# A change to a kernel

A Trainium2 kernel in raw Bass. Each change is traced through the code before it is run; then its result is given, and at the end why.

## The inputs

From the reference program:

~~~python
D_MODEL = 2048
BATCH = 1
SEQ = 256
DEPTH = 2
CHUNK = 64
N_META = 16
ROPE_THETA = 500000.0
NORM_EPS = 1e-5
N_A_LAYERS = DEPTH // 2
N_B_LAYERS = DEPTH - N_A_LAYERS
A_HEADS = 8
A_HEAD_DIM = D_MODEL // (2 * A_HEADS)
A_ROT = A_HEAD_DIM // 4
A_QBLOCK = 128
B_HEAD_DIM = 64
B_Q_HEADS = D_MODEL // B_HEAD_DIM
B_KV_HEADS = 4
B_GROUP = B_Q_HEADS // B_KV_HEADS
B_ROT = B_HEAD_DIM // 4
WINDOW = 128
WINDOW_CHUNKS = WINDOW // CHUNK
DEPTH_2 = 1
Q_BLOCK = 128
SB_HEAD_DIM = 128
SB_WIDTH = D_MODEL // 4
SB_HEADS = SB_WIDTH // SB_HEAD_DIM
FOX_HEAD_DIM = 128
FOX_WIDTH = D_MODEL // 4
FOX_HEADS = FOX_WIDTH // FOX_HEAD_DIM
RWKV_HEAD_DIM = 64
RWKV_WIDTH = D_MODEL // 2
RWKV_HEADS = RWKV_WIDTH // RWKV_HEAD_DIM
DECAY_LORA = 64
AAA_LORA = 64
GATE_LORA = 160
RWKV_IN = 3 * RWKV_WIDTH + DECAY_LORA + AAA_LORA + GATE_LORA
N_BRANCHES = 3
N_IN = 3 * SB_WIDTH + 3 * FOX_WIDTH + FOX_HEADS + RWKV_IN + N_BRANCHES * D_MODEL
D_FF = 4 * D_MODEL
RMS_EPS = 1e-6
def setup_inputs(seed=0):
    out = dict(first_inputs(seed))
    for name, value in second_inputs(seed + 1).items():
        if name != "x":
            out[name + "_2"] = value
    return out
def setup_inputs(seed=0):
    import zlib
    import numpy as np
    out = dict(_drawn_inputs(seed))
    spreads = {}
    factors = {'a_lambda_k2': 3.162,
     'a_subln': 4.431,
     'kv_norm': 8.0,
     'b_norm': 8.0,
     'b_sinks': 8.0,
     'rwkv_k_k_2': 51.884,
     'rwkv_ln_w_2': 2.737,
     'rwkv_ln_b_2': 25.241}
    for name, (base, spread) in spreads.items():
        noise = np.random.default_rng([zlib.crc32(name.encode()), seed]).standard_normal(out[name].shape)
        drawn = base * np.exp(spread * noise) if base else spread * noise
        out[name] = jnp.asarray(drawn.astype(out[name].dtype))
    for name, factor in factors.items():
        out[name] = (out[name] * factor).astype(out[name].dtype)
    return out
~~~

## The kernel

This version passes the check below. Parts that the changes do not touch are left out, as marked.

~~~python
from contextlib import ExitStack
import concourse.bass as bass
import numpy as np
from concourse import mybir
ALU = mybir.AluOpType
ACT = mybir.ActivationFunctionType
F32 = mybir.dt.float32
F32R = mybir.dt.float32r
AX = mybir.AxisListType
D = 2048
SEQ = 256
META = 16
NT = SEQ + META
KT = D // 128
# ... lines 15 to 29 left out
TILES = [("a", 8 * HEADS_A), ("a_out", 16), ("kv", 4), ("b", 8 * GROUPS_B), ("b_out", 16), ("zz", 33),
         ("rounds", 64), ("gates", 10), ("bc", 8), ("mix_out", 16), ("mlp", 2 * FF_TILES)]
FIRST = {}
for _name, _n in TILES:
    FIRST[_name] = sum(n for _, n in TILES[:len(FIRST)])
N_TILES = sum(n for _, n in TILES)
def columns(sizes):
    at, n = {}, 0
    for name, size in sizes:
        at[name] = (n, n + size)
# ... lines 40 to 46 left out
C_AT, C_N = columns([("ident", 128), ("ones", 128), ("hones", 128), ("tri", 128), ("after", 128),
# ... lines 48 to 53 left out
        self.sem, self.per = sem, len(names)
# ... lines 55 to 57 left out
    def step(self, name):
        self.now += 1
        if self.at_[name] != self.now:
            raise ValueError(f"step {name} out of order, at {self.now}")
        self.now %= self.per
        return 1
    def at(self, name, i=0):
        return self.at_[name] + self.per * i
# ... lines 66 to 77 left out
def build(nc, w, x, params, consts, lora, rows, out, spill):
    with ExitStack() as ctx:
        def sb(name, shape, dtype=F32):
            return ctx.enter_context(nc.sbuf_tensor(name, shape, dtype))
# ... lines 82 to 88 left out
        hh, hl = sb("hh", [128, KT, NT], F32R), sb("hl", [128, KT, NT], F32R)
# ... lines 90 to 101 left out
        ps = ctx.enter_context(nc.psum_tensor("ps", [128, 8, 512], F32))
        def c(name, rows=128):
            a, b = C_AT[name]
            return C[0:rows, a:b]
        def p(name, k=0, rows=128):
            return P[0:rows, P_AT[name][0] + k:P_AT[name][0] + k + 1]
        def carve(sizes):
            got, at = {}, 0
            for name, *shape in sizes:
                n = int(np.prod(shape))
                v = arena[:, at:at + n]
                if len(shape) == 2:
                    v = v.rearrange("p (a b) -> p a b", a=shape[0])
# ... lines 115 to 120 left out
        hi_done, lo_done, tile_done = sem("hi_done"), sem("lo_done"), sem("tile_done")
# ... lines 122 to 125 left out
        def phase(name, **steps):
            return {e: Steps(sem(f"{name}_{e}"), s.split()) for e, s in steps.items()}
        def done(phase_name, t, i=0, per=0):
            return FIRST[phase_name] + t + 1 + per * i
        def round_weights(act, phase_name, t, i=0, per=0):
            m = FIRST[phase_name] + t
# ... lines 132 to 140 left out
        def tile(pe, phase_name, t, i, per, parts, n, m=128, ready=None, late=()):
            q = FIRST[phase_name] + t
            slot = q % 2
            pe.wait_ge(hi_done, q + 1 + per * i)
            for acc, rh, rl, kts in parts:
                for kt in kts:
                    if ready is not None and kt % ready.size == 0:
                        pe.wait_ge(ready.V.sem, ready.V.at(f"l{kt // ready.size}"))
                    if kt == 12:
                        for steps, count in late:
                            pe.wait_ge(steps.sem, count)
                    nc.tensor.matmul(acc[0:m, 0:n], wh[:, slot, kt, 0:m], rh[:, kt, 0:n],
                                     start=(kt == kts[0]), stop=False)
                    nc.tensor.matmul(acc[0:m, 0:n], wh[:, slot, kt, 0:m], rl[:, kt, 0:n],
                                     start=False, stop=False)
            for acc, rh, rl, kts in parts:
                for kt in kts:
                    if kt % 8 == 0:
                        pe.wait_ge(lo_done, 2 * q + kt // 8 + 1 + 2 * per * i)
# ... lines 160 to 166 stand in the diff
                pe.wait_ge(steps.sem, count)
            pe.wait_ge(hi_done, q + 1 + ahead)
            for j in range(4):
                for b, acc in enumerate(accs):
                    tokens = slice(128 * b, 128 * b + 128)
# ... lines 172 to 177 stand in the diff
                for b, acc in enumerate(accs):
                    tokens = slice(128 * b, 128 * b + 128)
                    ins = nc.tensor.matmul(acc, rh[:, 4 * k + j, tokens], low[:, j, :], start=False,
                                           stop=(k == 3 and j == 3))
            return ins
        ALL = range(KT)
        def opening(pe, phase_name, acc, rh, rl, n, split, t=0):
            q = FIRST[phase_name] + t
            pe.wait_ge(hi_done, q + 1)
            for kts in (range(12), range(12, KT)):
                for kt in kts:
                    if kt % split.size == 0:
                        pe.wait_ge(split.V.sem, split.V.at(f"l{kt // split.size}"))
                    nc.tensor.matmul(acc[:, 0:n], wh[:, q % 2, kt, :], rh[:, kt, 0:n], start=(kt == 0), stop=False)
                    nc.tensor.matmul(acc[:, 0:n], wh[:, q % 2, kt, :], rl[:, kt, 0:n], start=False, stop=False)
                for kt in kts:
                    if kt % 8 == 0:
                        pe.wait_ge(lo_done, 2 * q + kt // 8 + 1)
                    ins = nc.tensor.matmul(acc[:, 0:n], wl[:, q % 2, kt, :], rh[:, kt, 0:n], start=False,
                                           stop=(kt == 15))
            return ins
        def opening_two(pe, phase_name, accs, rh, rl, n, split):
            for kts in (range(12), range(12, KT)):
                for t, acc in enumerate(accs):
                    q = FIRST[phase_name] + t
                    pe.wait_ge(hi_done, q + 1)
                    for kt in kts:
                        if t == 0 and kt % split.size == 0:
                            pe.wait_ge(split.V.sem, split.V.at(f"l{kt // split.size}"))
                        nc.tensor.matmul(acc[:, 0:n], wh[:, q % 2, kt, :], rh[:, kt, 0:n], start=(kt == 0), stop=False)
                        nc.tensor.matmul(acc[:, 0:n], wh[:, q % 2, kt, :], rl[:, kt, 0:n], start=False, stop=False)
                    for kt in kts:
                        if kt % 8 == 0:
                            pe.wait_ge(lo_done, 2 * q + kt // 8 + 1)
                        ins = nc.tensor.matmul(acc[:, 0:n], wl[:, q % 2, kt, :], rh[:, kt, 0:n], start=False,
# ... lines 213 to 215 left out
        def opening_by_quarter(pe, phase_name, accs, rh, rl, n, split):
            first_ = FIRST[phase_name]
            def high(t, kts):
                for kt in kts:
                    nc.tensor.matmul(accs[t][:, 0:n], wh[:, (first_ + t) % 2, kt, :], rh[:, kt, 0:n], start=(kt == 0),
                                     stop=False)
                    nc.tensor.matmul(accs[t][:, 0:n], wh[:, (first_ + t) % 2, kt, :], rl[:, kt, 0:n], start=False,
                                     stop=False)
            def low(t, kts):
                q = first_ + t
                for kt in kts:
                    if kt % 8 == 0:
                        pe.wait_ge(lo_done, 2 * q + kt // 8 + 1)
                    ins = nc.tensor.matmul(accs[t][:, 0:n], wl[:, q % 2, kt, :], rh[:, kt, 0:n], start=False,
# ... lines 230 to 248 left out
        def part(pe, phase_name, t, k, acc, rh, rl, n):
            q = FIRST[phase_name] + t
            slot = q % 2
            if k == 0:
                pe.wait_ge(hi_done, q + 1)
            if k < 4:
                for kt in range(4 * k, 4 * k + 4):
                    nc.tensor.matmul(acc[:, 0:n], wh[:, slot, kt, :], rh[:, kt, 0:n], start=(kt == 0), stop=False)
                    ins = nc.tensor.matmul(acc[:, 0:n], wh[:, slot, kt, :], rl[:, kt, 0:n], start=False, stop=False)
            else:
                pe.wait_ge(lo_done, 2 * q + k - 3)
                for kt in range(8 * (k - 4), 8 * (k - 4) + 8):
                    ins = nc.tensor.matmul(acc[:, 0:n], wl[:, slot, kt, :], rh[:, kt, 0:n], start=False,
                                           stop=(kt == 15))
            return ins
# ... lines 264 to 267 left out
        def spin(bank, src, n):
            for _ in range(n):
                nc.tensor.matmul(ps[:, bank, 0:128], src, src, start=True, stop=True)
        class Split:
            size = 4
            def __init__(self, name, src, pair, n):
                self.src, self.pair, self.n = src, pair, n
                s = phase(name, a="h0 h1 h2 h3", v="l0 l1 l2 l3")
# ... lines 276 to 296 left out
        class Early:
            def __init__(self, name, gain, pair, n, ready, temps):
                self.gain, self.pair, self.n, self.ready = gain, pair, n, ready
                s = phase(name, a=" ".join(f"q{k} y{k} h{k}" for k in range(KT)),
                          v="l0 " + " ".join(f"s{k} l{k}" for k in range(1, KT)))
# ... lines 302 to 330 left out
        class Factor:
            def __init__(self, name, early, eps_col, at):
                self.early, self.eps_col, self.n = early, eps_col, early.n
                s = phase(name, t="sum all", a="root", v="var meta col")
# ... lines 335 to 362 left out
            def pe_all(self, eng):
                eng.wait_ge(self.V.sem, self.V.at("col"))
                for b, (cols, m) in enumerate(self.blocks):
                    ins = mm(self.out[:, cols], self.col[0:m, b:b + 1].to_broadcast([m, 128]),
                             c("ident", m)[:, 0:m])
                ins.then_inc(self.T.sem, self.T.step("all"))
        class TwoNorms:
            def __init__(self, name, gains, n, ready, temps):
                self.gains, self.n, self.ready = gains, n, ready
                s = phase(name, a=" ".join(f"q{k} y{k} h{k}" for k in range(KT)) + " root n0 n1 n2 n3",
                          v="gain l0 " + " ".join(f"s{k} l{k}" for k in range(1, KT))
                            + " v1 v2 col rs z0 m0 m1 l_0 m2 l_1 z1 m3 l_2 z2 l_3 " + " ".join(f"x{k}" for k in range(KT)),
# ... lines 375 to 415 left out
            def dve_col(self, eng):
                V = self.V
                eng.wait_ge(self.T.sem, self.T.at("sum"))
                nc.vector.tensor_scalar(self.col[:, 0:2], self.means[:, 0:2], 1e-5, None, ALU.add)\
                    .then_inc(V.sem, V.step("v1"))
                eng.wait_ge(V.sem, V.at("v1"))
# ... lines 422 to 431 left out
            def pe_all(self, eng):
                eng.wait_ge(self.V.sem, self.V.at("col"))
                for k in range(4):
                    ins = mm(self.running[:, 128 * k:128 * k + 128], self.col[:, k:k + 1].to_broadcast([128, 128]),
                             c("ident"))
# ... lines 437 to 439 left out
            def act_pair(self, eng, k):
                eng.wait_ge(self.V.sem, self.V.at(f"m{k}"))
                nc.scalar.activation(hh[:, 4 * k:4 * k + 4, 0:self.n], self.normed(k), ACT.Copy)\
                    .then_inc(self.A.sem, self.A.step(f"n{k}"))
            def dve_pair(self, eng):
                A, V, n = self.A, self.V, self.n
                r1, r = self.running[:, 0:n], self.running[:, n:2 * n]
                def land(t):
                    eng.wait_ge(tile_done, done("zz", t))
                    nc.vector.tensor_tensor(fz["z"][:, t, :], ps[:, 6 + t % 2, 0:n], self.rs, ALU.mult)\
                        .then_inc(V.sem, V.step(f"z{t}"))
# ... lines 451 to 456 left out
                def rest(k):
                    f = slice(4 * k, 4 * k + 4)
                    eng.wait_ge(A.sem, A.at(f"n{k}"))
                    nc.vector.tensor_tensor(hl[:, f, 0:n], self.normed(k), hh[:, f, 0:n].bitcast(F32), ALU.subtract)\
# ... lines 461 to 711 left out
        def attn_a_pe(pe):
# ... lines 713 to 717 left out
            for i in range(HEADS_A):
                for t in range(0 if i else 2, 7):
# ... lines 720 to 731 left out
                    elif t:
                        if t == 6:
                            attn_a_scores(pe, i, lower, upper)
                        tile(pe, "a", 8 * i + t, 0, 0, [(acc, hh, hl, ALL)], NT).then_inc(tile_done, 1)
# ... lines 736 to 741 left out
                pe.wait_ge(A.sem, A.at("v1", i))
# ... lines 743 to 745 left out
                nc.tensor.transpose(ps[:, 2, 0:128], p0[:, 0, META:144], c("ident"))
                nc.tensor.transpose(ps[:, 2, 128:256], p1[:, 0, META:144], c("ident"))
                nc.tensor.transpose(ps[:, 2, 256:384], p1[:, 0, 144:NT], c("ident"))
                nc.tensor.transpose(ps[0:META, 3, 0:128], p0[:, 0, 0:META], c("ident"))
                nc.tensor.transpose(ps[0:META, 3, 128:256], p1[:, 0, 0:META], c("ident"))
                nc.tensor.transpose(ps[0:META, 3, 256:NT], pm[0:META, 0, :], c("ident", META)[:, 0:META])\
                    .then_inc(T.sem, T.step("wt"))
# ... lines 753 to 768 left out
        def attn_a_scores(pe, i, lower, upper):
# ... lines 770 to 784 left out
            pe.wait_ge(A.sem, A.at("v1", i))
# ... lines 786 to 795 left out
        def attn_a_act(act):
            A, T, V = SA["a"], SA["t"], SA["v"]
            for i in range(HEADS_A):
# ... lines 799 to 823 left out
                if i:
                    act.wait_ge(T.sem, T.at("wt", i - 1))
# ... lines 826 to 840 left out
                act.wait_ge(T.sem, T.at("wt", i))
# ... lines 842 to 863 left out
        def attn_a_dve(dve):
# ... lines 865 to 901 left out
            for i in range(HEADS_A):
# ... lines 903 to 917 left out
                for tok in range(2):
                    nc.vector.tensor_scalar(fa["v"][:, tok, :], ps[:, 2, 256 * tok:256 * tok + 256],
                                            st[:, A_COL + tok:A_COL + tok + 1], None, ALU.mult)\
                        .then_inc(V.sem, V.step(("v0", "v")[tok]))
# ... lines 922 to 929 left out
                nc.vector.tensor_scalar(odd, odd, st[:, LAM:LAM + 1], None, ALU.mult)\
                    .then_inc(V.sem, V.step("rl"))
                dve.wait_ge(V.sem, V.at("rl", i))
# ... lines 933 to 943 left out
                dve.wait_ge(T.sem, T.at("wt", i))
# ... lines 945 to 984 left out
        SK = phase("kv", a="c0 c1 k10 m10 k11 m11", t="vt",
                   v="rs cosr sinr shuf rsin rcos radd k00 m00 k01 m01 v2 v3 neg0 neg1 neg2 neg3 neg4 ns v table")
        STEPS_B = 4 * GROUPS_B
        SQ = phase("b_q", a="q", v="rcos shuf rsin radd")
        SB = phase("attn_b", a="e0 e1 e2 e3 es wx g", t="sc wt pv",
# ... lines 990 to 994 left out
        def kv_pe(pe):
            early = early_kv.V
            for t in range(4):
                acc = ps[:, t, :]
                if t >= 2:
                    tile(pe, "kv", t, 0, 0, [(acc, kh, kl, ALL)], NT).then_inc(tile_done, 1)
                    continue
                for k in range(6):
# ... lines 1003 to 1008 left out
                    ins = part(pe, "kv", t, k, acc, kh, kl, NT)
# ... lines 1010 to 1078 left out
        def turn_kv(pe):
            pe.wait_ge(SK["v"].sem, SK["v"].at("v3"))
            kv = f2["kv"]
            for b in range(5):
                keys = slice(64 * b - 64, 64 * b) if b else slice(NT - 64, NT)
                for k in range(2):
                    for a in range(2):
                        at = 256 * (b % 2) + 128 * k
                        ins = mm(ps[64 * a:64 * a + 64, 4 + b // 2, at:at + 128], kv[:, 2 + k, keys], c("ident"))
            ins\
                .then_inc(SK["t"].sem, SK["t"].step("vt"))
        def attn_b_pe(pe):
# ... lines 1091 to 1096 left out
            tile(pe, "b", 0, 0, 0, [(ps[:, 0, :], hh, hl, ALL)], SEQ, ready=split_b).then_inc(tile_done, 1)
            turn_kv(pe)
            pe.wait_ge(SK["a"].sem, SK["a"].at("m11"))
            for s in range(STEPS_B):
# ... lines 1101 to 1114 left out
                if not ends:
                    pe.wait_ge(SQ["a"].sem, SQ["a"].at("q", s))
                    tile(pe, "b", 1 + 2 * s, 0, 0, [(ps[:, 0, :], hh, hl, ALL)], SEQ).then_inc(tile_done, 1)
# ... lines 1118 to 1120 left out
                for k in range(4):
                    part(pe, "b", n, k, ps[:, 1, :], hh, hl, SEQ)
# ... lines 1123 to 1125 left out
                def turn(o, w_, blk):
                    return nc.tensor.transpose(o, w_[:, 2 * blk:2 * blk + 2, :].rearrange("p a k -> p (a k)"),
                                               c("ident"))
# ... lines 1129 to 1134 left out
                turn(ps[:, 7, 384:512], p1, 0)\
                    .then_inc(T.sem, T.step("wt"))
                for k in (4, 5):
                    ins = part(pe, "b", n, k, ps[:, 1, :], hh, hl, SEQ)
# ... lines 1139 to 1156 left out
        def attn_b_act(act):
# ... lines 1158 to 1166 left out
            for s in range(STEPS_B):
                ends = s == STEPS_B - 1
                act.wait_ge(V.sem, V.at("sn", s))
                if s:
                    act.wait_ge(T.sem, T.at("wt", s - 1))
# ... lines 1172 to 1184 left out
                act.wait_ge(T.sem, T.at("wt", s))
# ... lines 1186 to 1194 left out
        def attn_b_dve(dve):
# ... lines 1196 to 1224 left out
            for s in range(STEPS_B):
# ... lines 1226 to 1255 left out
                dve.wait_ge(T.sem, T.at("wt", s))
# ... lines 1257 to 1265 left out
                nc.vector.tensor_tensor(og[:, s, 0:256], ps[:, 4 + s % 2, 0:256], f2["gb"][:, s % 2, :], ALU.mult)\
                    .then_inc(V.sem, V.step("o"))
            split_bo.quarter_dve(dve, 3)
        b_out = Product("b_out", "b_out", (gh, gl), SEQ, xT, add=True, split=split_bo, after="zz")
# ... lines 1270 to 1276 stand in the diff
                    ("BQ", 8, 64), ("CA", 8, 64), ("CQ", 8, 64), ("X", 8, 64), ("Y", 8, 64), ("bT", 8, 64),
                    ("cT", 8, 64), ("vT", 8, 64), ("gab", 4, 256), ("tab", 4, 256), ("a", 2, 256), ("ec", 2, 256),
                    ("enc", 2, 256), ("t1", 2, 256), ("g", 2, 256), ("bon", 2, 256), ("S", 128), ("R", 128), ("U", 128),
                    ("M", 8, 64), ("lw", 2, 384), ("om", RW_TILES, 3)])
        fz = carve([("pair_y", KT * SEQ), ("z", 24, 256), ("vv", 8, 256), ("p", 4, 384), ("q", 4, 384), ("u", 4, 384),
# ... lines 1282 to 1284 left out
        gab, tab, om = fr["gab"], fr["tab"], fr["om"]
        tmp = {n: og[:, 2 * k:2 * k + 2, 0:256] for k, n in enumerate("r k v kk".split())}
        tmp.update({n: fr[n] for n in "a ec enc t1 g bon".split()})
        zs = C[:, C_AT["cos_a"][0]:C_AT["cos_a"][0] + 1024].rearrange("p (a b) -> p a b", a=4)
# ... lines 1289 to 1295 stand in the diff
        fsm = zs[0:SB_HEADS, 3, :]
# ... lines 1297 to 1309 stand in the diff
                        pe.wait_ge(two.V.sem, two.V.at(f"z{t - 2}"))
                    acc = ps[:, 6 + t % 2, :]
                    if t == 3:
                        opening(pe, "zz", acc, hh, hl, SEQ, Quarters(two.V, "l_"), t).then_inc(tile_done, 1)
                    elif t < 3:
                        for k in range(6):
                            if t == 0 and k in (0, 3):
                                pe.wait_ge(two.V.sem, two.V.at("l11" if k == 0 else "l15"))
                            if t == 0 and k == 4:
                                two.pe_sum(pe)
                            if t == 1 and k == 1:
                                two.pe_all(pe)
                            ins = part(pe, "zz", t, k, acc, uh, ul, SEQ)
                        ins.then_inc(tile_done, 1)
                    else:
# ... lines 1325 to 1338 stand in the diff
                    mm(o, vv[:, 4 * k + h, 0:128], W[:, h, 0:256], stop=False)
                    ins = mm(o[:, 128:256], vv[:, 4 * k + h, 128:256], W[:, h, 256:384], start=False)
# ... lines 1341 to 1348 stand in the diff
                ins = on_mask(ps[:, h, 256:384], zk_a[:, h, 128:256], zq_a[:, h, 128:256])
            ins\
                .then_inc(T.sem, T.step("z"))
            dense(range(13, 17))
            pe.wait_ge(V.sem, V.at("m1"))
            pe.wait_ge(A.sem, A.at("zm2"))
            for h in H4:
# ... lines 1356 to 1361 left out
            ins\
                .then_inc(T.sem, T.step("logw"))
            dense(range(17, 18))
            pe.wait_ge(A.sem, A.at("ew"))
            weigh(0, "ya")
            dense(range(18, 24))
            pe.wait_ge(V.sem, V.at("sq_b"))
# ... lines 1369 to 1378 stand in the diff
                on_mask(o[:, 0:128], sel, ncum[:, 0:128])
                on_mask(o[:, 128:384], zq_b[:, k, 128:256], zk_b[:, k, :])
# ... lines 1381 to 1391 stand in the diff
                nc.tensor.transpose(ps[:, h, 128:256], pr[:, h, 128:256], c("ident"))
                ins = nc.tensor.transpose(ps[:, h, 256:384], pr[:, h, 256:384], c("ident"))
            ins\
                .then_inc(T.sem, T.step("wt"))
            dense(range(28, 30))
            pe.wait_ge(V.sem, V.at("wt"))
            pe.wait_ge(A.sem, A.at("vb"))
            weigh(1, "yb")
            dense(range(30, 33))
        def zz_act(act):
            A, T, V = ST["a"], ST["t"], ST["v"]
            vv, f = fz["vv"], fz["fs"]
            zz = ps[:, 0:4, 0:384]
            place = {12: zs[:, 0, :], 13: zs[32:64, 2, :], 14: zs[:, 1, :]}
            def land(ts):
# ... lines 1407 to 1413 stand in the diff
                        nc.scalar.activation(fsm, acc[0:SB_HEADS], ACT.Copy)
                        acc = acc[32:64]
                    if t < 27:
                        dst = place[t] if t in place else z[:, t if t < 12 else t - 3, :]
                        nc.scalar.activation(dst, acc, ACT.Copy)\
                            .then_inc(SZ.sem, SZ.step(f"z{t}"))
                    else:
                        p_, q = (t - 27) // 3, (t - 27) % 3
                        if t == 27:
                            act.wait_ge(SLZ.sem, SLZ.at("om"))
                        nc.scalar.activation(tmp["rkv"[q]][:, p_, :], acc, ACT.Copy, scale=om[:, p_, q:q + 1])\
                            .then_inc(SZ.sem, SZ.step(f"z{t}"))
            two.act_root(act)
            act.dma_start(fr["lw"], lora[:, 0:2, :]).then_inc(lora_in, 16)
            land(range(0, 1))
            two.act_pair(act, 0)
            two.act_pair(act, 1)
            land(range(1, 2))
            two.act_pair(act, 2)
            two.act_pair(act, 3)
# ... lines 1434 to 1443 stand in the diff
            land(range(13, 14))
            act.wait_ge(A.sem, A.at("abs"))
            nc.scalar.activation(fz["q"], fz["q"], ACT.Exp, scale=-1.0)\
                .then_inc(A.sem, A.step("exp"))
            land(range(14, 15))
# ... lines 1449 to 1451 left out
            nc.scalar.activation(u, zz, ACT.Relu)\
# ... lines 1453 to 1458 left out
            land(range(15, 17))
            act.wait_ge(T.sem, T.at("logw"))
            act.wait_ge(V.sem, V.at("l"))
            nc.scalar.activation(fz["q"], zz, ACT.Exp)\
                .then_inc(A.sem, A.step("ew"))
            land(range(17, 18))
            act.wait_ge(T.sem, T.at("ya"))
            nc.scalar.activation(yh[:, 0:4, :], ybank, ACT.Copy)\
                .then_inc(A.sem, A.step("ya"))
            land(range(18, 19))
            act.wait_ge(V.sem, V.at("fb"))
# ... lines 1470 to 1479 left out
            land(range(19, 20))
# ... lines 1481 to 1489 left out
            land(range(20, 25))
            act.wait_ge(V.sem, V.at("nb"))
            for h in H4:
                for k, s_ in enumerate((slice(0, 128), slice(128, 384))):
                    q = 4 * k + h
                    nc.scalar.activation(fz["p"][:, h, s_], ps[:, h, s_], ACT.Exp,
# ... lines 1496 to 1506 stand in the diff
            land(range(30, 33))
        def zz_dve(dve):
            A, T, V, Q = ST["a"], ST["t"], ST["v"], SS["v"]
            flat = "p a b -> p (a b)"
            L, f = fz["p"], fz["fs"]
            old = og[:, 0, 0:256]
            dve.wait_ge(SZ.sem, SZ.at("z3"))
            dve.wait_ge(two.V.sem, two.V.at("z2"))
# ... lines 1515 to 1529 left out
            for k, (name, j, rows, t) in enumerate((("mu_wa", 0, slice(0, 128), 12), ("mu_g", 0, slice(0, 128), 14),
                                                    ("mu_g", 1, slice(32, 64), 13))):
                x_ = zs[rows, k, :]
                dve.wait_ge(SZ.sem, SZ.at(f"z{t}"))
# ... lines 1534 to 1543 left out
            dve.wait_ge(SZ.sem, SZ.at("z13"))
            nc.vector.tensor_scalar(f[0:4, 0, :], fsm, p("bf", 0, 4), None, ALU.add)\
                .then_inc(V.sem, V.step("fb"))
            dve.wait_ge(A.sem, A.at("ya"))
            nc.vector.tensor_tensor(yl[:, 0:4, :], ybank, yh[:, 0:4, :].bitcast(F32), ALU.subtract)\
                .then_inc(V.sem, V.step("ya"))
# ... lines 1550 to 1563 left out
            dve.wait_ge(SZ.sem, SZ.at("z18"))
# ... lines 1565 to 1578 left out
            for h in H4:
# ... lines 1580 to 1584 left out
            dve.wait_ge(T.sem, T.at("wt"))
            nc.vector.tensor_copy(fz["q"], ps[:, 0:4, 0:384])\
                .then_inc(V.sem, V.step("wt"))
            def landed(t):
                p_, q = (t - 27) // 3, (t - 27) % 3
                o = tmp["rkv"[q]][:, p_, 1:256]
                dve.wait_ge(SZ.sem, SZ.at(f"z{t}"))
# ... lines 1592 to 1596 left out
            dve.wait_ge(A.sem, A.at("yb"))
            nc.vector.tensor_tensor(yl[:, 4:8, :], ybank, yh[:, 4:8, :].bitcast(F32), ALU.subtract)\
                .then_inc(V.sem, V.step("yb"))
# ... lines 1600 to 1604 left out
        SH = phase("rw_head", v="kk0 kk1", a="sqk nrm", t="kk")
        SLR = phase("low_rank", t="lora")["t"]
        SW = phase("rwkv",
                   a="w0 w1 a0 a1 g ea ec enc end vT bT cT " + " ".join(f"t1_{b}" for b in lv)
                     + " " + " ".join(f"U{n}" for n in range(NCH)) + " sqy root",
                   t="grams bon tr " + " ".join(f"T{b} dY{b}" for b in lv)
                     + " " + " ".join(f"R{n} U{n} y{n}" for n in range(NCH)) + " mean var",
                   v="cum cb am0 am1 k2 a q ka b c rk0 rk1 rkk LT BQ CA CQ ya0 ya1 bonus x0 x1 M2 yb0 yb1 "
                     "M4 X2 Y2 M8 X4 Y4 M16 X8 Y8 M32 X16 Y16 Y32 "
                     + " ".join(f"R{n} S{n} P{n}" if 0 < n < NCH - 1 else (f"R{n} P{n}" if n == 0 else f"R{n}")
                                for n in range(NCH))
                     + " ys yc grec gn gl0 gl1 gb gy")
        SF = phase("fill", a="f0 f1 f2 f3 f4 g4 f5 f6 f7 f8 f9 f10 f11 f12 f13 f14 f15 g15")["a"]
        SL = phase("land", v="l5 l6 l7 l8 l9 l10")["v"]
        SHB = phase("first_half", t="b4 b15")["t"]
        SKN = phase("key_norm", v="max rec kkn")["v"]
        SMA = phase("merge_a", v="prod sum")["v"]
        SMB = phase("merge_b", v="prod sum")["v"]
        SY = phase("split_yc", a="h0 h1", v="l0 l1")
# ... lines 1624 to 1632 left out
        def bank(t):
            return 6 + t % 2 if t < 4 else 6 + (t - 5) % 2
        def freed(pe, i, t):
# ... lines 1636 to 1640 left out
            elif t < 5:
                pe.wait_ge(SF.sem, SF.at(f"f{t - 2}", i))
            elif t < 7:
                pe.wait_ge(SF.sem, SF.at(("f4", "g4")[t - 5], i))
            elif t < 13 and i < ROUNDS - 1:
# ... lines 1646 to 1648 left out
        def fill(pe, i, parts):
            for part in parts:
                t, k = part // 6, part % 6
                q = FIRST["rounds"] + 16 * i + t
# ... lines 1653 to 1656 left out
                if t in (4, 15):
                    if k == 0:
                        pe.wait_ge(ST["v"].sem, ST["v"].at("yb"))
# ... lines 1660 to 1680 left out
                    continue
                acc = ps[:, bank(t), 0:SEQ]
                if k < 4:
                    for kt in range(4 * k, 4 * k + 4):
                        mm(acc, wh[:, slot, kt, :], hh[:, kt, 0:SEQ], start=(kt == 0), stop=False)
                        mm(acc, wh[:, slot, kt, :], hl[:, kt, 0:SEQ], start=False, stop=False)
                else:
                    pe.wait_ge(lo_done, 2 * q + k - 3)
                    for kt in range(8 * (k - 4), 8 * (k - 4) + 8):
                        ins = mm(acc, wl[:, slot, kt, :], hh[:, kt, 0:SEQ], start=False, stop=(kt == 15))
                    if k == 5:
                        ins.then_inc(tile_done, 1)
        def branch_out(act, i, t):
            q = FIRST["rounds"] + 16 * i + t
# ... lines 1695 to 1706 left out
        def gate_out(act, i, t):
            act.wait_ge(tile_done, FIRST["rounds"] + 16 * i + t + 1)
            acc = ps[:, bank(t), 0:SEQ]
# ... lines 1710 to 1716 left out
            elif i == ROUNDS - 1:
                nc.scalar.activation(gc[:, t - 5, :], acc, ACT.Sigmoid)\
                    .then_inc(SF.sem, SF.step(f"f{t}"))
            else:
# ... lines 1721 to 1726 left out
                nc.scalar.activation(tmp[z_][:, p_, :], acc, ACT.Copy,
                                     scale=om[:, 2 * i + 2 + p_, "rkv".index(z_):"rkv".index(z_) + 1])\
                    .then_inc(SF.sem, SF.step(f"f{t}"))
        def take(act, i, t):
            if t in (4, 15):
                branch_out(act, i, t)
            elif t in (3, 14):
                gate_out(act, i, t)
                round_weights(act, "rounds", 16 * i + t + 2)
            else:
                act.wait_ge(tile_done, FIRST["rounds"] + 16 * i + t + 1)
                round_weights(act, "rounds", 16 * i + t + 2)
                gate_out(act, i, t)
        def land(dve, i, t):
            if i == ROUNDS - 1:
                return
            z_, p_ = LAND[t]
            o = tmp[z_][:, p_, 1:256]
            dve.wait_ge(SF.sem, SF.at(f"f{t}", i))
            nc.vector.scalar_tensor_tensor(out=o, in0=ps[:, bank(t), 0:255],
                                           scalar=col(2 * i + 2 + p_, "rkv".index(z_)), in1=o,
                                           op0=ALU.mult, op1=ALU.add)\
                .then_inc(SL.sem, SL.step(f"l{t}"))
# ... lines 1750 to 1758 left out
        def rwkv_pe(pe):
# ... lines 1760 to 1785 left out
            for i in range(ROUNDS):
# ... lines 1787 to 1855 left out
                for n in range(NCH):
                    two, y_ = chunk[n], slice(64 * n, 64 * n + 64)
# ... lines 1858 to 2186 left out
        def bc_pe(pe):
            for t in range(10):
# ... lines 2189 to 2192 left out
                tile(pe, "gates", t, 0, 0, [(ps[:, 6 + t % 2, :], hh, hl, ALL)], SEQ).then_inc(tile_done, 1)
# ... lines 2194 to 2291 left out
        def mix_pe(pe):
            A, T, V = SX["a"], SX["t"], SX["v"]
            opening_two(pe, "mix_out", (ps[:, 0, :], ps[:, 1, :]), hh, hl, SEQ, split_m)
            for t in range(2, KT):
                if t >= 4:
                    pe.wait_ge(V.sem, V.at(f"g{t - 4}"))
                tile(pe, "mix_out", t, 0, 0, [(ps[:, t % 4, :], hh, hl, ALL)], SEQ).then_inc(tile_done, 1)
# ... lines 2299 to 2348 left out
                    act.wait_ge(V.sem, V.at("both"))
# ... lines 2350 to 2368 left out
            nc.vector.tensor_tensor(fx["both"], P[:, a:a + KT], P[:, b:b + KT], ALU.mult)\
                .then_inc(V.sem, V.step("both"))
# ... lines 2371 to 2411 left out
        def mlp_pe(pe):
# ... lines 2413 to 2423 left out
            def body(i):
                for t in range(2 if i == 0 else 0, 16):
# ... lines 2426 to 2429 left out
                    tile(pe, "mlp", t, i, 32, [(ps[:, t % 4, :], hh, hl, ALL)], SEQ).then_inc(tile_done, 1)
                for fb in range(4):
                    accs = [ps[:, 2 * (fb % 2) + b, :] for b in range(2)]
                    pe.wait_ge(V.sem, V.at(f"d{fb - 2}" if fb >= 2 else f"sq{13 + 2 * fb}", i))
                    for k in range(4):
                        hidden = ((A, A.at(f"hi{4 * k + 3}", i)), (V, V.at(f"lo{4 * k + 3}", i)))
                        token_tile(pe, FIRST["mlp"] + 16 + 4 * fb + k, 32 * i, k, accs, gh, gl,
                                   late=hidden if fb == 0 else ()).then_inc(tile_done, 1)
# ... lines 2438 to 2445 left out
        def mlp_act(act):
# ... lines 2447 to 2455 left out
            def body(i):
# ... lines 2457 to 2460 left out
                for t in range(16):
# ... lines 2462 to 2464 left out
                    elif ran(i - 1):
# ... lines 2466 to 2492 left out
        def mlp_dve(dve):
            A, V = SU["a"], SU["v"]
            Q, N = SN2["a"], SN2["v"]
            def hidden(t):
# ... lines 2497 to 2509 left out
                elif 7 <= t < 10:
# ... lines 2511 to 2516 left out
                elif t == 10:
# ... lines 2518 to 2627 left out
        def _(act):
# ... lines 2629 to 2633 left out
            b_out.act(act, two)
# ... lines 2635 to 2640 left out
        def _(dve):
# ... lines 2642 to 2652 left out
            two.dve_gain(dve)
            b_out.dve_early(dve, two)
            two.dve_col(dve)
            two.dve_pair(dve)
# ... lines 2657 to 2676 left out
        def _(pool):
# ... lines 2678 to 2685 left out
            for low_, high_ in ((1, FIRST["b"] // 2), (FIRST["b"] // 2, N_TILES // 2)):
# ... lines 2687 to 2693 left out
def constants():
# ... lines 2695 to 2697 left out
    t = {
        "ident": np.eye(128), "ones": np.ones((128, 128)), "hones": same, "tri": row >= col,
# ... lines 2700 to 2726 left out
def lay_out(w):
    tiles = np.zeros((128, N_TILES, TILE), np.float32)
    n = 0
    def put(m):
        nonlocal n
        for k in range(0, m.shape[1], 128):
            cols = m[:, k:k + 128]
            c = cols.shape[1]
            tiles[:, n].reshape(128, 16, 128)[:, :, 0:c] = cols.reshape(16, 128, c).transpose(1, 0, 2)
# ... lines 2736 to 2742 stand in the diff
                n += 1
    a, b, z = w["a_w_in"][0], w["b_w_in"][0], w["w_in_2"][0]
    for h in range(HEADS_A):
        for part in (1, 0, 2, 3):
            put(a[:, D * part + 256 * h:D * part + 256 * h + 256])
    for g in range(8):
        put(w["a_w_out"][0][:, 256 * g:256 * g + 256])
    for g in range(2):
        put(w["w_kv"][:, 256 * g:256 * g + 256])
    put(b[:, 0:128])
    for k in range(16):
        if k < 15:
            put(b[:, 128 * k + 128:128 * k + 256])
        put(b[:, D + 128 * k:D + 128 * k + 128])
    for g in range(8):
        put(w["b_w_out"][0][:, 256 * g:256 * g + 256])
    wa, gates = IN_R + 3072, IN_R + 3072 + 288
    def put_rkv(j):
        for q in range(3):
            c = IN_R + 1024 * q + 128 * j
            put(z[:, c:c + 128])
# ... lines 2764 to 2774 stand in the diff
    wc = w["w_branch_c_2"][0]
    def put_group(k):
        for ob in (k, k + 1):
            put_gate(0, ob)
            put_gate(1, ob)
        put(np.concatenate([wab[:, 128 * ob:128 * ob + 128] for ob in (k, k + 1)]))
# ... lines 2781 to 2791 left out
    for j in range(8):
        put(np.concatenate([wc[:, 128 * k:128 * k + 128] for k in (2 * j, 2 * j + 1)]))
# ... lines 2794 to 2798 left out
    for g in range(8):
        put(w["w_out_2"][0][:, 256 * g:256 * g + 256])
    for b_ in range(4):
        f = slice(2048 * b_, 2048 * b_ + 2048)
        put(w["w_mlp_up_2"][0][:, f])
        put_rows(w["w_mlp_down_2"][0][f, :])
    assert n == N_TILES, (n, N_TILES)
    p = np.zeros((128, P_N), np.float32)
    def cols(name, v, k=0):
# ... lines 2808 to 2810 left out
        p[0:rows, P_AT[name][0] + k:P_AT[name][0] + k + v.shape[1]] = v
# ... lines 2812 to 2832 left out
def kernel(**inputs):
# ... lines 2834 to 2841 left out
    args = [nc.dram_tensor(n, a.shape, F32, kind="ExternalInput").ap() for n, a in arrays.items()]
# ... lines 2843 to 2847 left out
~~~

## The check

Each version is built for the chip and then run in the instruction-level simulator with its race detector on. The run must end, and the outputs must be finite and agree with the reference within bounds. A version can fail by a data race, a semaphore race, a deadlock, NaN or inf, wrong values, a read of memory that it has not written, or a refusal by the build. The simulator fills memory that was never written with NaN and refuses most reads of bytes that still belong to an earlier tile.

## Change 1, to the kernel above

~~~diff
--- before.py
+++ after.py
@@ -160,7 +160,7 @@
                     ins = nc.tensor.matmul(acc[0:m, 0:n], wl[:, slot, kt, 0:m], rh[:, kt, 0:n],
                                            start=False, stop=(kt == kts[-1]))
             return ins
-        def token_tile(pe, q, ahead, k, accs, rh, rl, late=()):
+        def token_tile(pe, q, ahead, k, accs, rh, rl, late=(), between=None):
             slot = q % 2
             high, low = (x[:, slot, :, :].rearrange("p (k c) n -> p k (c n)", k=4) for x in (wh, wl))
             for steps, count in late:
@@ -172,6 +172,8 @@
                     nc.tensor.matmul(acc, rh[:, 4 * k + j, tokens], high[:, j, :], start=(k == 0 and j == 0),
                                      stop=False)
                     nc.tensor.matmul(acc, rl[:, 4 * k + j, tokens], high[:, j, :], start=False, stop=False)
+                if between is not None:
+                    between(j)
             for j in range(4):
                 if j % 2 == 0:
                     pe.wait_ge(lo_done, 2 * q + j // 2 + 1 + 2 * ahead)
@@ -1270,7 +1272,8 @@
         two = TwoNorms("two", ("fin", "mix_pre"), SEQ, b_out.blocks(),
                        carve([("pairs", 2 * PAIR), ("sq", 2, 2 * SEQ), ("sum", 2 * SEQ), ("gain", KT), ("col", 4), ("rs", SEQ)]))
         NCH = SEQ // CHUNK
-        SZ = phase("zz", a=" ".join(f"z{t}" for t in range(3, 33)))["a"]
+        VALUES = (8, 9, 10, 11, 23, 24, 25, 26)
+        SZ = phase("zz", a=" ".join(f"z{t}" for t in range(3, 33) if t not in VALUES))["a"]
         SLZ = phase("land_z", v="om l0 l1 l2 l3 l4 l5")["v"]
         SS = phase("rw_small", a="tanh sig0 sig1", v=" ".join(f"d{k} n{k} m{k}" for k in range(3)))
         fr = carve([("pair_y", KT * SEQ), ("gc", 6, 256), ("aq", 8, 128), ("bx", 8, 64), ("cx", 8, 64), ("LT", 8, 64),
@@ -1289,7 +1292,7 @@
         H4 = range(4)
         ST = phase("attn_z",
                    a="va abs exp ln relu zm0 zm1 zm2 ew ya fabs fexp fln frelu " + " ".join(f"x{k}" for k in range(8)) + " vb yb",
-                   t="v0 z logw ya f v1 wt yb",
+                   t="z logw ya f wt yb",
                    v="sq_a l m0 m1 fb ya fl ncum fm0 fm1 fm2 sq_b mx0 mx1 nb rr " + " ".join(f"n{k}" for k in range(8)) + " wt yb")
         z, u = fz["z"], fz["u"]
         zq_a, zk_a, zv_a, zq_b, zk_b, zv_b = (z[:, 4 * k:4 * k + 4, :] for k in range(6))
@@ -1297,13 +1300,29 @@
         F_MX, F_NB, F_RS, F_RR = 32, 40, 48, 56
         SMALL = {13: 64}
         ybank = ps[:, 4:6, :].rearrange("p a (b c) -> p (a b) c", b=2)
+        value_bank = ps[:, 4:6, :].rearrange("p t (h d) -> p t h d", h=4)
+        def by_token(x):
+            return x.rearrange("p h (t d) -> p t h d", t=2)
         def zz_pe(pe):
             A, T, V = ST["a"], ST["t"], ST["v"]
             L, W, pr, vv = fz["p"], fz["q"], fz["p"], fz["vv"]
+            def value_tile(t, between=None):
+                k = VALUES.index(t) % 4
+                if t == 8:
+                    pe.wait_ge(two.V.sem, two.V.at(f"x{KT - 1}"))
+                if t == 23:
+                    pe.wait_ge(V.sem, V.at("ya"))
+                token_tile(pe, FIRST["zz"] + t, 0, k, (ps[:, 4, :], ps[:, 5, :]), hh, hl, between=between)\
+                    .then_inc(tile_done, 1)
             def dense(ts):
                 for t in ts:
+                    if t in VALUES:
+                        value_tile(t)
+                        continue
                     if t >= 29:
                         pe.wait_ge(SLZ.sem, SLZ.at(f"l{t - 29}"))
+                    elif t in (12, 13, 27, 28):
+                        pe.wait_ge(SZ.sem, SZ.at(f"z{t - 6}"))
                     elif t >= 5:
                         pe.wait_ge(SZ.sem, SZ.at(f"z{t - 2}"))
                     elif t >= 2:
@@ -1325,14 +1344,6 @@
                         tile(pe, "zz", t, 0, 0, [(acc, hh, hl, ALL)], SEQ, m=SMALL.get(t, 128)).then_inc(tile_done, 1)
             def on_mask(o, lhsT, rhs):
                 return nc.tensor.matmul(o, lhsT, rhs, start=False, stop=True, skip_group_check=True)
-            def turn_v(zv, step):
-                for h in H4:
-                    for tok in range(2):
-                        bank, at = 4 + h // 2, 256 * (h % 2) + 128 * tok
-                        ins = nc.tensor.transpose(ps[:, bank, at:at + 128], zv[:, h, 128 * tok:128 * tok + 128],
-                                                  c("ident"))
-                ins\
-                    .then_inc(T.sem, T.step(step))
             def weigh(k, step):
                 for h in H4:
                     o = ps[:, 4 + h // 2, 256 * (h % 2):256 * (h % 2) + 256]
@@ -1341,8 +1352,6 @@
                 ins\
                     .then_inc(T.sem, T.step(step))
             dense(range(0, 13))
-            pe.wait_ge(SZ.sem, SZ.at("z11"))
-            turn_v(zv_a, "v0")
             pe.wait_ge(V.sem, V.at("sq_a"))
             for h in H4:
                 mm(ps[:, h, 0:256], zk_a[:, h, 0:128], zq_a[:, h, :])
@@ -1369,10 +1378,7 @@
             pe.wait_ge(V.sem, V.at("fm2"))
             pe.wait_ge(SZ.sem, SZ.at("z22"))
             ncum = fz["fs"][0:4, 0, :]
-            for k in range(6):
-                ins = part(pe, "zz", 24, k, ps[:, 6, :], hh, hl, SEQ)
-                if k >= 4:
-                    continue
+            def forget_scores(k):
                 o = ps[:, k, :]
                 sel = c("sel", 4)[:, 128 * k:128 * k + 128]
                 on_mask(o[:, 0:128], zq_b[:, k, 0:128], zk_b[:, k, 0:128])
@@ -1381,11 +1387,8 @@
                 ins = on_mask(o[:, 128:384], sel, ncum)
                 if k == 3:
                     ins.then_inc(T.sem, T.step("f"))
-            ins.then_inc(tile_done, 1)
+            value_tile(24, between=forget_scores)
             dense(range(25, 28))
-            pe.wait_ge(SZ.sem, SZ.at("z26"))
-            pe.wait_ge(V.sem, V.at("ya"))
-            turn_v(zv_b, "v1")
             pe.wait_ge(V.sem, V.at("n7"))
             for h in H4:
                 nc.tensor.transpose(ps[:, h, 0:128], pr[:, h, 0:128], c("ident"))
@@ -1407,7 +1410,7 @@
                 for t in ts:
                     act.wait_ge(tile_done, done("zz", t))
                     round_weights(act, "zz", t + 2)
-                    if t < 3:
+                    if t < 3 or t in VALUES:
                         continue
                     acc = ps[:, 6 + t % 2, 0:256]
                     if t == 13:
@@ -1434,10 +1437,10 @@
             land(range(2, 9))
             act.wait_ge(two.V.sem, two.V.at(f"x{KT - 1}"))
             act.dma_start(spill, xT[:, :, 0:SEQ]).then_inc(x_spilled, 16)
-            land(range(9, 13))
-            act.wait_ge(T.sem, T.at("v0"))
-            nc.scalar.activation(vv[:, 0:4, :], ybank, ACT.Copy)\
+            land(range(9, 12))
+            nc.scalar.activation(by_token(vv[:, 0:4, :]), value_bank, ACT.Copy)\
                 .then_inc(A.sem, A.step("va"))
+            land(range(12, 13))
             act.wait_ge(T.sem, T.at("z"))
             nc.scalar.activation(fz["q"], zz, ACT.Abs)\
                 .then_inc(A.sem, A.step("abs"))
@@ -1496,11 +1499,10 @@
                                                 bias=st[:, F_NB + q:F_NB + q + 1],
                                                 accum_out=st[:, F_RS + q:F_RS + q + 1])\
                         .then_inc(A.sem, A.step(f"x{2 * h + k}"))
-            land(range(25, 28))
-            act.wait_ge(T.sem, T.at("v1"))
-            nc.scalar.activation(vv[:, 4:8, :], ybank, ACT.Copy)\
+            land(range(25, 27))
+            nc.scalar.activation(by_token(vv[:, 4:8, :]), value_bank, ACT.Copy)\
                 .then_inc(A.sem, A.step("vb"))
-            land(range(28, 30))
+            land(range(27, 30))
             act.wait_ge(T.sem, T.at("yb"))
             nc.scalar.activation(yh[:, 4:8, :], ybank, ACT.Copy)\
                 .then_inc(A.sem, A.step("yb"))
@@ -2736,7 +2738,7 @@
             n += 1
     def put_rows(m):
         nonlocal n
-        for fb in range(4):
+        for fb in range(m.shape[1] // 512):
             for k in range(4):
                 rows = m[512 * k:512 * k + 512, 512 * fb:512 * fb + 512]
                 tiles[:, n] = rows.reshape(4, 128, 512).transpose(1, 0, 2).reshape(128, TILE)
@@ -2764,11 +2766,13 @@
     def put_gate(part, k):
         c = gates + D * part + 128 * k
         put(z[:, c:c + 128])
-    put(z[:, 0:1536])
+    put(z[:, 0:1024])
+    put_rows(z[:, 1024:1536])
     put(z[:, wa:wa + 128])
     put(np.concatenate([z[:, 3072:3076], np.zeros((D, 28), np.float32), z[:, wa + 256:wa + 288]], axis=1))
     put(z[:, wa + 128:wa + 256])
-    put(z[:, 1536:3072])
+    put(z[:, 1536:2560])
+    put_rows(z[:, 2560:3072])
     put_rkv(0)
     put_rkv(1)
     wab = np.concatenate([w[f"w_branch_{k}_2"][0] for k in "ab"])
~~~

### Trace

1. The hunks in order.
   - `token_tile` gains `between`, called after the high passes of each `j`.
   - `SZ` loses the steps z8..z11 and z23..z26.
   - `ST["t"]` loses v0 and v1.
   - `value_bank` and `by_token` are new views of banks 4 and 5 and of `vv`.
   - `value_tile` is new. It writes banks 4 and 5 and waits for x15 at tile 8 and for V "ya" at tile 23.
   - `dense` routes the value tiles there, and tiles 12, 13, 27, 28 wait for z{t-6}.
   - `turn_v` goes, together with the PE waits for z11, z26 and V "ya" that stood before its calls.
   - `forget_scores` becomes a callback of tile 24.
   - ACT skips landing value tiles and copies `value_bank` for "va" and "vb".
   - `put_rows` takes its block count from the width, and two 512-column groups of `z` are laid out by rows.

2. Weight layout. Tiles 0..7 come from `put(z[:, 0:1024])`. `put_rows(z[:, 1024:1536])` has 512 // 512 = 1 block and four k, so it gives tiles 8..11. Tiles 12, 13, 14 follow. `put(z[:, 1536:2560])` gives 15..22, and `put_rows(z[:, 2560:3072])` gives 23..26. The MLP down call is 2048 wide, so it still makes 4 blocks and `N_TILES` holds. `VALUES` matches these indices.

3. Values computed by tile 8 (k=0). `high` is [128, 4, 512]. For j=0, b=0 the stationary operand is `hh[:, 0, 0:128]` and the moving operand is 512 columns into bank 4 with start=True; b=1 does the same in bank 5. Tile 9 uses rows 512..1023 against `hh` blocks 4..7, and tile 11 closes with k=3, j=3. The contraction covers all 16 blocks with hh·wh, hl·wh and hh·wl, the same three products as before. Each output is 512 fp32, exactly one bank.

4. Does the start flag clear anything live? The PSUM page of the Trainium skill limits the clear to the output's bank and quadrants. Banks 4 and 5 each get one start per group, at k=0. During tile 24 `forget_scores` writes banks 0..3 with start=False, so neither side's bits are disturbed. Between tiles 23 and 26 no printed PE line outside the value tiles writes banks 4 or 5. The open group survives.

5. Is the token-major result put where `weigh` expects it? The old transpose put head h, token block tok at `vv[:, h, 128*tok + d]`. The new source element is bank 4+t, column 128h+d, and `by_token` maps (t, h, d) to `vv[:, h, 128t+d]`. `weigh` reads `vv[:, 4*k + h, 0:128]` and 128:256, which are token blocks 0 and 1. The layouts agree. The operands are fp32 ACT copies from PSUM to SBUF with three free dimensions, within the four-pair layout on the SBUF page.

6. Step names. `land` does `if t < 3 or t in VALUES: continue` before `SZ.step`, so the order z3..z7, z12..z22, z27..z32 matches the new list. Printed users of `SZ.at` are z3, z12, z13, z14, z18, z22 and z{t} for t≥27, all present. In `dense`, t=5,6,7 ask z3,z4,z5; t=12,13 ask z6,z7; t=14..22 ask z12..z20; t=27,28 ask z21,z22. None names a missing step. T order on PE is z, logw, ya, f, wt, yb, as listed.

7. Banks 6 and 7. Tile 12 uses bank 6, last used by tile 6, and waits for z6. Tile 13 uses bank 7 after tile 7, with z7. Tile 27 uses bank 7 after tile 21, and tile 28 bank 6 after tile 22; their waits are z21 and z22. Tile 29 waits for l0, the DVE landing of 27. Every reuse has its reader awaited.

8. Banks 4 and 5, first use. Formerly z11 came after ACT's own wait for x15, so the transposes were behind the norm work. Now tile 8 waits directly on `two.V.at(f"x{KT - 1}")`. Can this deadlock? In the old code ACT waited for x15 after landing 8, so x15 did not need the landing of tile 9, but could it need tile 8? The `two.V` list puts the x steps straight after l_3, whose visible inputs are the n steps and tiles 0..2. The lines issuing x are left out. Nothing printed ties x to z8, and a hidden wait naming z8 would no longer resolve. No cycle is shown.

9. Banks 4 and 5, later uses. "va" runs after `land(range(9, 12))`, which waits for tile_done of 11. The next writer is `weigh(0, "ya")` behind A "ew", later on ACT than "va". ACT "ya" and then DVE "ya" read `ybank`, and DVE waits for A "ya" first. Tile 23 waits for V "ya", so both readers are finished. That step needs only T "ya" and the land of 17, both before tile 23, so no cycle. "vb" follows tile_done of 26, and `weigh(1, "yb")` waits for A "vb".

10. What did the removed PE wait for z11 also protect? The scores read `zk_a[:, h]`, tiles 4..7. V "sq_a" visibly follows only z3 and two's z2; its remaining lines are left out, so z7 may not be in it. At tile 12 PE waits only for z6, so head 3 needs another closing line. Tile 12 also waits `pe.wait_ge(hi_done, q + 1 + per * i)`. The rounding of weight tile 12 is issued by ACT in `land` at t=10, through `round_weights(act, "zz", t + 2)`, after the copy of z7 at t=7. The ACT queue is strict FIFO by the PSUM page, and that rounding itself waits for tile 10. PE therefore sees `hi_done` for tile 12 only after the z7 copy, provided the increment sits on ACT's rounding, as its caller indicates; its body is left out.

11. The second group keeps its explicit `SZ.at("z22")` before reading `zk_b`. Removing z26 takes away only the guard of `zv_b`, which has no reader left. `wt` overwrites banks 0..3 behind V "n7", unchanged.

12. Tile flow on ACT. Value tiles still run `round_weights` for t+2 after tile_done, so slots recycle as before. Tile 24's `tile_done` comes from the last low matmul, after T "f". ACT lands 24 and then waits for "nb", which can use "f". Tiles 25 and 26 have their weights from lands 23 and 24. A order is va, abs, …, x7, vb, yb: kept.

13. Early overwrite of `vv`? "va" still follows ACT's x15 wait, so no norm scratch is live there beyond what the old order allowed. "vb" writes the other half, whose only printed reader is `weigh(1)`.

14. Weighing: values, layout, step counts and bank reuse all close. The riskiest new access is the score matmul reading z7 without its own wait; it rests on `hi_done` of tile 12 coming from ACT after that copy. Second is the x15 wait at tile 8. The forecast is a pass, with the residual risk a data race on z7.

Verdict before the run: it passes the check (chance of passing: 82 in 100).

### Result

The version passed the check. It also gave the right result on a Trainium2 chip.

## Why change 1 passed

A near version failed with a data race:

~~~text
PsumBankConflict: PSUM bank conflict (core 0): PE WRITE(ps) and the earlier DVE READ(ps) both use PSUM bank 5, partitions 0-31, and nothing orders them: the earlier instruction is DVE instruction #750 and engine PE is only synchronized with DVE instructions through #734.
[cut]
~~~

From that version to this one:

~~~diff
--- before.py
+++ after.py
@@ -1309,4 +1309,6 @@
             def value_tile(t, between=None):
                 k = VALUES.index(t) % 4
+                if t == 8:
+                    pe.wait_ge(two.V.sem, two.V.at(f"x{KT - 1}"))
                 if t == 23:
                     pe.wait_ge(V.sem, V.at("ya"))
~~~

The most exposed place is the first value tile. The transposes of `turn_v(zv_a, "v0")` used to be the first attention writes to banks 4 and 5. They stood behind `pe.wait_ge(SZ.sem, SZ.at("z11"))`. ACT issued z11 only after `act.wait_ge(two.V.sem, two.V.at(f"x{KT - 1}"))`, so PE was indirectly behind DVE's x15.

The change has tile 8 write `(ps[:, 4, :], ps[:, 5, :])` directly. Landing 8 comes before that ACT wait, so the old indirect order does not cover the new write. What covers it is the two lines `if t == 8:` and the PE wait for `two.V.at(f"x{KT - 1}")`.

The near version differs only by lacking them. Its message names a PE write and DVE read #750 in bank 5, with PE synchronized with DVE only through #734. The write is likely one of tile 8's matmuls and the read likely one of the norm's, at or before x15. The message names neither line, and the norm's reads are left out.

The deciding rule comes from the message and the PSUM page: two engines on one bank and quadrant must be ordered, even for different bytes. This version passed both the simulator and the chip. The near version on a chip: not run.

The trace in hindsight. Step 8 decided it. It saw that z11 used to stand behind ACT's x15 wait and that tile 8 now waits for x15 directly. It then tested that wait only for deadlock and did not name the DVE read of bank 5 that it orders.

Step 9 is false in "needs only T "ya" and the land of 17". V "ya" also follows V "fb", which waits for z13, and DVE's earlier steps. The printed ones precede tile 23, so its conclusion stands.

Steps 8, 10 and 12 rest on left-out lines: the x steps, the body of `round_weights`, and the inputs of "nb". The passes settle that no deadlock occurs at x15 and that the checker finds the z7 reads ordered. They do not show that `hi_done` is the line that orders them.

To carry over. When a matmul is made to write directly into PSUM banks that a later step used to write, find which other engine's reads the old wait covered indirectly, and check that a wait before the new, earlier write covers them by bank and quadrant.
